# A change to a kernel

A Trainium2 kernel in Tile. Each change is traced through the code before it is run; then its result is given, and at the end why.

## The inputs

From the reference program:

~~~python
D_MODEL = 1024
BATCH = 1
SEQ = 512
DEPTH = 2
DEC_BATCH = 8
DEC_SEQ = 8
PAST_LEN = 1024
PAGE_SIZE = 128
N_EVEN = (DEPTH + 1) // 2
N_ODD = DEPTH // 2
A_WIDTH = D_MODEL // 2
CHUNK = 128
A_GROUPS = 4
A_GROUP_DIM = A_WIDTH // A_GROUPS
B_HEADS = 4
B_QK_DIM = 64
B_V_DIM = 2 * B_QK_DIM
B_WIDTH = B_HEADS * B_V_DIM
IN_EVEN_WIDTH = 2 * A_WIDTH + 2 * B_HEADS * 2 * B_QK_DIM + B_WIDTH
Q_BLOCK = 128
SCALE = B_QK_DIM ** -0.5
SSM_GROUP = 16
SSM_GROUPS = D_MODEL // SSM_GROUP
SSM_STATE = 64
D_FF = ((8 * D_MODEL // 3 + 255) // 256) * 256
EPS = 1e-6
kernel_name = 'hybrid_sgu_diffattn_s5_step'
_first_inputs = setup_inputs
_narrow_inputs = setup_inputs
~~~

The reference program's inputs, by name, type and shape:

~~~text
x_prompt: float32 [1, 512, 1024]
x_sample: float32 [8, 8, 1024]
cache_k: float32 [1, 80, 128, 4, 128]
cache_v: float32 [1, 80, 128, 4, 128]
page_table: int32 [8, 8]
state_ssm_re: float32 [1, 8, 64, 64]
state_ssm_im: float32 [1, 8, 64, 64]
norm_mix: float32 [2, 1024]
norm_ffn: float32 [2, 1024]
norm_final: float32 [1024]
w_in_even: float32 [1, 1024, 2560]
w_out_even: float32 [1, 1024, 1024]
sgu_norm: float32 [1, 512]
sgu_w: float32 [1, 4, 128, 128]
sgu_b: float32 [1, 4, 128]
lambda_q1: float32 [1, 64]
lambda_k1: float32 [1, 64]
lambda_q2: float32 [1, 64]
lambda_k2: float32 [1, 64]
attn_subln: float32 [1, 128]
ssm_a_re: float32 [1, 64, 64]
ssm_a_im: float32 [1, 64, 64]
ssm_log_dt: float32 [1, 64]
ssm_b_re: float32 [1, 64, 64, 16]
ssm_b_im: float32 [1, 64, 64, 16]
ssm_c_re: float32 [1, 64, 16, 64]
ssm_c_im: float32 [1, 64, 16, 64]
ssm_d: float32 [1, 1024]
w_glu: float32 [1, 1024, 2048]
b_glu: float32 [1, 2048]
w_ffn_in: float32 [2, 1024, 5632]
w_ffn_out: float32 [2, 2816, 1024]
~~~

## The kernel

This version passes the check below. Parts that the changes do not touch are left out, as marked.

~~~python
import math
from contextlib import ExitStack
import concourse.bass as bass
import concourse.tile as tile
from concourse import mybir
from concourse._compat import with_exitstack
from concourse.masks import make_identity
F32 = mybir.dt.float32
F32R = mybir.dt.float32r
I32 = mybir.dt.int32
AF = mybir.ActivationFunctionType
ALU = mybir.AluOpType
AX = mybir.AxisListType
P = 128
NT = 576
NP = 512
HF = 288
DM = 1024
KD = 8
FF = 2816
NF = 22
# ... lines 22 to 29 stand in the diff
        self.sides = []
    def add(self, gen, pace):
        s = [gen, pace, 0.0]
        self.sides.append(s)
        return s
    def tick(self, amount=1.0):
        for s in list(self.sides):
            s[2] += s[1] * amount
            while s[2] >= 1.0 and s in self.sides:
                s[2] -= 1.0
                self.step(s)
    def step(self, s):
        try:
# ... lines 43 to 48 stand in the diff
            for s in todo:
                if s in self.sides:
                    self.step(s)
@with_exitstack
def kernel_body(ctx, tc, I, O, stop=None, dbg=None):
    nc = tc.nc
    V, A, G, PE, SP = nc.vector, nc.scalar, nc.gpsimd, nc.tensor, nc.sync
    cp = ctx.enter_context(tc.tile_pool(name="cp", bufs=1))
    wr = ctx.enter_context(tc.tile_pool(name="wr", bufs=NWR))
    wh = ctx.enter_context(tc.tile_pool(name="wh", bufs=2))
    ring = ctx.enter_context(tc.tile_pool(name="ring", bufs=NR))
    ap = ctx.enter_context(tc.tile_pool(name="ap", bufs=NA))
    pg = ctx.enter_context(tc.tile_pool(name="pg", bufs=NPG))
# ... lines 62 to 67 left out
    def nm(s):
        cnt[0] += 1
        return f"{s}_{cnt[0]}"
    def blk(name, shape=(P, NT), dt=F32):
        return ring.tile(list(shape), dt, tag="ring", name=nm(name))
    def ablk(name, shape=(P, NT), dt=F32):
        return ap.tile(list(shape), dt, tag="ap", name=nm(name))
    def small(name, n, dt=F32):
        return sm.tile([P, n], dt, tag=f"sm{n}", name=nm(name))
    def bank(name, shape=(P, 512)):
        return ps.tile(list(shape), F32, tag="bank", name=nm(name))
    def mbank(name):
        return pm.tile([P, 512], F32, tag="mm", name=nm(name))
    def const(name, shape, dt=F32):
        return cp.tile(list(shape), dt, tag=name, name=name)
    def half(t, hf):
        return t[:, HF * hf:HF * hf + HF]
    def h2(t):
        return t.rearrange("p (h c) -> p h c", h=2)
    def f32(t):
        return t.bitcast(F32)
    drv = Driver()
    ident = const("ident", [P, P])
    make_identity(nc, ident)
# ... lines 92 to 98 stand in the diff
        r0 += n
    NV = r0
    vps = bank("vps")
# ... lines 102 to 109 stand in the diff
            n = P if i < 4 else 64
            src = I["x_prompt"][0, P * i:P * i + P] if i < 4 else I["x_sample"].rearrange("b t d -> (b t) d")
            xt[i][hf] = blk("xt", (P, 512))
            SP.dma_start(out=xt[i][hf][0:n], in_=src[:, 512 * hf:512 * hf + 512])
    def rsqrt(v, n, parts=P):
        ii = small("rsi", n, I32)[0:parts]
        V.tensor_scalar(ii, v.bitcast(I32), 1, None, op0=ALU.logical_shift_right)
# ... lines 117 to 130 left out
    def bcast_rows(rstd):
        pb = [bank("rbp"), bank("rbq")]
        rb = rp.tile([P, NT], F32, tag="rb", name=nm("rb"))
# ... lines 134 to 144 left out
    def split(src, scale=None):
        hi = blk("hi", dt=F32R)
        lo = blk("lo", dt=F32R)
        if scale is None:
            A.copy(hi, src)
            V.tensor_tensor(lo, src, f32(hi), op=ALU.subtract)
        else:
            A.activation(hi, src, AF.Copy, scale=scale)
            V.scalar_tensor_tensor(lo, src, scale, f32(hi), op0=ALU.mult, op1=ALU.subtract)
        return hi, lo
    units = []
    def unit(pairs, nk, body, key=None):
        units.append(dict(w=pairs, nk=nk, body=body))
# ... lines 158 to 167 left out
    def wsplit(raw, nk, o, lo_eng=None):
        hi = wh.tile([P, 8, P], F32R, tag="wh", name=nm("wh"))
        lo = wh.tile([P, 8, P], F32R, tag="wl", name=nm("wl"))
        src = raw[:, 0:nk, o:o + P]
# ... lines 172 to 174 left out
    def unit_mm(hl, xs, nk, evac, kmajor):
        hi, lo = hl
# ... lines 177 to 200 left out
    class Stream:
        def __init__(self):
# ... lines 203 to 205 left out
            self.done = 0
        def push(self, parts, nk, xs, evac, kmajor=False):
            ld = dict(load=parts, lnk=nk)
            for j in range(2):
                self.q.append(dict(ld=ld, j=j, nk=nk, xs=xs, evac=evac[j], km=kmajor and j == 0))
        def prefetch(self):
            while self.nl < len(self.q) and self.nl < self.done + 2 * NWR:
# ... lines 213 to 216 left out
            while self.nsp < len(self.q) and self.nsp < self.done + 2:
                u = self.q[self.nsp]
                u["hl"] = wsplit(u["ld"]["raw"], u["nk"], P * u["j"], G if self.nsp < 2 else None)
                self.nsp += 1
        def run(self, upto):
            while self.done < upto:
                self.prefetch()
                u = self.q[self.done]
                for _ in unit_mm(u["hl"], u["xs"], u["nk"], u["evac"], u["km"]):
                    drv.tick()
                self.done += 1
    W = Stream()
    w_in = I["w_in_even"][0]
    gx = [None] * KD
    qT = [None] * 4
    kT = [None] * 4
# ... lines 233 to 243 stand in the diff
               kmajor=(dst is qT and j == 0))
    for dst, c0 in ((qT, 1024), (kT, 1536), (vbT, 2048), (vT, 512), (uT, 0)):
        for j in range(2):
            push_in(dst, c0, j)
    W.prefetch()
    dX = [dp.tile([P, NT], F32, name=f"dX{k}") for k in range(KD)]
    ssq0 = small("ssq0", 10)
    V.memset(ssq0, 0.0)
    for hf in range(2):
        for i in range(5):
            n = P if i < 4 else 64
            junk = blk("junk", (P, 512))
            A.activation(junk[0:n], xt[i][hf][0:n], AF.Square, accum_out=ssq0[0:n, 2 * i + hf:2 * i + hf + 1])
    for k in range(KD):
        hf, c = k // 4, (k % 4) * P
        pa, pb = (bank("xT"), bank("xU")) if k % 2 == 0 else (mbank("xT"), bank("xU"))
        for i in range(4):
            PE.transpose(pa[:, P * i:P * i + P], xt[i][hf][:, c:c + P], ident)
        PE.transpose(pb[:, 0:64], xt[4][hf][0:64, c:c + P], ident[0:64, 0:64])
        hi = blk("gxh", dt=F32R)
        lo = blk("gxl", dt=F32R)
        x0 = blk("x")
        gk = g_mix0[:, k:k + 1]
        for pt, cs in ((pa, slice(0, NP)), (pb[:, 0:64], slice(NP, NT))):
            A.activation(hi[:, cs], pt, AF.Copy, scale=gk)
            V.scalar_tensor_tensor(lo[:, cs], pt, gk, f32(hi[:, cs]), op0=ALU.mult, op1=ALU.subtract)
            V.tensor_copy(x0[:, cs], pt)
        A.dma_start(out=dX[k], in_=x0)
        gx[k] = (hi, lo)
    class Stat0:
        rb = None
        def steps(self):
            yield
            s5 = small("s5", 5)
            V.tensor_reduce(s5, ssq0.rearrange("p (i h) -> p i h", h=2), axis=AX.X, op=ALU.add)
# ... lines 279 to 282 left out
        def start(self):
            self.gen = drv.add(self.steps(), 1.0)
        def need(self):
            if self.rb is None:
                drv.drain(self.gen)
# ... lines 288 to 290 left out
    def rows_out(srcT, h, po, smp):
        tp = bank("rows")
        for i in range(4):
            PE.transpose(tp[:, P * i:P * i + P], srcT[h][:, P * i:P * i + P], ident)
        tq = bank("rowt")
        PE.transpose(tq[0:64, 0:P], srcT[h][:, NP:NT], ident)
        t = blk("rows", (P, 4, P))
        A.copy(t, tp.rearrange("p (i d) -> p i d", i=4))
        V.tensor_copy(smp[:, h, :], tq[0:64, 0:P])
        SP.dma_start(out=po[0, 0].rearrange("(i p) h d -> h p i d", p=P)[h], in_=t)
        return t
# ... lines 302 to 307 stand in the diff
        V.tensor_copy(smp["kn"][:, h, :], kT[h][:, NP:NT])
        rows_out(kT, h, O[2], smp["ks"])
# ... lines 310 to 323 stand in the diff
    A.dma_start(out=sub_b, in_=I["attn_subln"][0:1].partition_broadcast(P).rearrange("p o d -> p (o d)"))
    lamt = blk("lamt", (P, 256))
    for n, key in enumerate(("lambda_q1", "lambda_k1", "lambda_q2", "lambda_k2")):
        A.dma_start(out=lamt[:, 64 * n:64 * n + 64], in_=I[key][0:1].partition_broadcast(P).rearrange("p o d -> p (o d)"))
    sgw = blk("sgw", (P, 4, P))
    A.dma_start(out=sgw, in_=I["sgu_w"][0].rearrange("g t s -> t g s"))
    ptt = blk("ptt", (P, 64, 2), I32)
    A.dma_start(out=ptt, in_=I["page_table"].rearrange("a b -> (a b)").bitcast(I32)
                .rearrange("(n two) -> n two", two=2).partition_broadcast(P))
# ... lines 333 to 336 left out
    lams = const("lams", [P, 4])
    V.tensor_reduce(lams[:, 0:2], lamp.rearrange("p (a c) -> p a c", a=2), axis=AX.X, op=ALU.add)
    A.activation(lams[:, 0:2], lams[:, 0:2], AF.Exp)
    V.scalar_tensor_tensor(lams[:, 2:3], lams[:, 0:1], LAM0, lams[:, 1:2], op0=ALU.add, op1=ALU.subtract)
    V.tensor_scalar(lams[:, 3:4], lams[:, 2:3], -1.0, None, op0=ALU.mult)
    neglam = lams[:, 3:4]
    V.tensor_scalar(sub_b, sub_b, 1.0 - LAM0, None, op0=ALU.mult)
    cmask = const("cmask", [P, P])
    G.memset(cmask, 0.0)
    G.affine_select(out=cmask, in_=cmask, compare_op=ALU.is_ge, fill=-1e30, base=0, pattern=[[-1, P]], channel_multiplier=1)
    wps = bank("wps")
    for g in range(4):
        PE.transpose(wps[:, P * g:P * g + P], sgw[:, g, :], ident)
    WT = blk("WT", (P, 4, P))
    A.copy(WT, wps.rearrange("p (g t) -> p g t", g=4))
    G.affine_select(out=WT, in_=WT, compare_op=ALU.is_ge, fill=0.0, base=0, pattern=[[0, 4], [1, P]], channel_multiplier=-1)
# ... lines 353 to 367 left out
    G.iota(coli, pattern=[[1, P]], base=0, channel_multiplier=0)
# ... lines 369 to 379 left out
    G.iota(mtmp2[:, 0:112], pattern=[[0, 14], [1, 8]], base=0, channel_multiplier=0)
# ... lines 381 to 384 left out
    V.tensor_scalar(maskw.rearrange("p a b -> p (a b)"), maskw.rearrange("p a b -> p (a b)"), 1.0, 1e30,
                    op0=ALU.subtract, op1=ALU.mult)
    pidx = const("pidx", [P, 64], I32)
    V.scalar_tensor_tensor(pidx, ptt[:, :, 0], P, ri[:, 0:1].to_broadcast([P, 64]), op0=ALU.mult, op1=ALU.add)
    bmask = const("bmask", [64, 8, 8])
    bm1 = small("bm1", P, I32)
    G.iota(bm1[0:64, 0:64], pattern=[[1, 8], [0, 8]], base=0, channel_multiplier=0)
# ... lines 392 to 397 left out
    V.tensor_scalar(bmask.rearrange("p a b -> p (a b)"), bm4[0:64, 0:64], bm3[0:64, 0:1], None, op0=ALU.is_equal)
    w8 = blk("w8", (8, 4, 8, 8))
    V.tensor_copy(w8, WT[0:8, :, 0:8].unsqueeze(2).to_broadcast([8, 4, 8, 8]))
    r8 = const("r8", [8, 8, 8])
    V.tensor_copy(r8, ident[0:8, 0:8].unsqueeze(1).to_broadcast([8, 8, 8]))
    bps = bank("bps")
    PE.matmul(bps[0:64, 0:256], lhsT=r8.rearrange("p a b -> p (a b)"), rhs=w8.rearrange("p g a b -> p (g a b)"), start=True, stop=True)
# ... lines 405 to 412 stand in the diff
            es = []
            sums = small("sums", 2)
            for e in range(2):
                sp = bank("S")
                PE.matmul(sp[:, 0:n], lhsT=qT[h][64 * e:64 * e + 64, P * i:P * i + P],
                          rhs=kT[h][64 * e:64 * e + 64, 0:n], start=True, stop=True)
                V.tensor_tensor(sp[:, n - P:n], sp[:, n - P:n], cmask, op=ALU.add)
                m = small("m", 1)
                V.reduce_max(m, sp[:, 0:n], axis=AX.X)
# ... lines 422 to 424 left out
                A.activation(p[:, 0:n], sp[:, 0:n], AF.Exp, bias=nmx, scale=0.125, accum_out=sums[:, e:e + 1])
                es.append(p)
            return es, sums
        def weights(i, es, sums):
# ... lines 429 to 434 left out
            tp = bank("AT")
            for j in range(i + 1):
                PE.transpose(tp[:, P * j:P * j + P], es[0][:, P * j:P * j + P], ident)
            at = blk("at", (P, 512))
            A.copy(at[:, 0:n], tp[:, 0:n])
            return at
        def values(h, i, at, o):
            op = bank("O")
            for j in range(i + 1):
                PE.matmul(op[:, 0:P], lhsT=at[:, P * j:P * j + P], rhs=Vh[h][:, j, :],
                          start=(j == 0), stop=(j == i))
            V.tensor_copy(o[:, P * i:P * i + P], op[:, 0:P])
        def normed(h, o):
            sq = blk("osq", (P, 512))
            G.tensor_tensor(sq, o, o, op=ALU.mult)
            ss = small("oss", 4)
            V.tensor_reduce(ss, sq.rearrange("p (i d) -> p i d", i=4), axis=AX.X, op=ALU.add)
            r = rstd_from(ss, 4, P)
            o4 = o.rearrange("p (i d) -> p i d", i=4)
            V.tensor_tensor(o4, o4, sub_b.unsqueeze(1).to_broadcast([P, 4, P]), op=ALU.mult)
            V.tensor_tensor(o4, o4, r.unsqueeze(2).to_broadcast([P, 4, P]), op=ALU.mult)
        def out(h, o):
# ... lines 457 to 464 stand in the diff
            if t < len(todo):
                pr[t] = probs(*todo[t])
                yield
            if 0 <= t - 1 < len(todo):
                at[t - 1] = weights(todo[t - 1][1], *pr.pop(t - 1))
                yield
            if 0 <= t - 2 < len(todo):
# ... lines 472 to 477 stand in the diff
                yield
            if 0 <= t - 4 < len(todo) and todo[t - 4][1] == 3:
                h = todo[t - 4][0]
                out(h, o.pop(h))
                yield
    def sample_attn():
        Qz = [ablk("Qz", (P, 2, NB, 32)) for _ in range(2)]
        for t in Qz:
            G.memset(t, 0.0)
        for h in range(4):
            for e in range(2):
                for par in range(2):
                    dst = Qz[h // 2][64 * e:64 * e + 64, h % 2, :, 16 * par + 8 * e:16 * par + 8 * e + 8]
                    dst = dst.rearrange("p (bp two) q -> p bp two q", two=2)[:, :, par, :]
                    src = qT[h][64 * e:64 * e + 64, NP:NT].rearrange("p (bp two q) -> p bp two q", two=2, q=8)[:, :, par, :]
                    V.tensor_copy(dst, src)
        OS = [ablk("OS", (P, 4, P)) for _ in range(2)]
        atn = ablk("atn", (64, 4, 80))
# ... lines 496 to 535 stand in the diff
            for b2 in range(2):
                for h in range(4):
                    PE.matmul(sp[32 * h:32 * h + 32, 0:64], lhsT=Qz[h // 2][:, h % 2, 2 * bp + b2, :], rhs=kn[:, h, :],
                              start=(b2 == 0), stop=(b2 == 1), tile_position=(0, 32 * h))
            sn = small("sn", 64)
            V.tensor_tensor(sn, sp[:, 0:64], maskw[:, 6 - 2 * bp:14 - 2 * bp, :].rearrange("p a b -> p (a b)"), op=ALU.add)
            V.reduce_max(mx[:, 2:3], sn, axis=AX.X)
            nmx = small("nmx", 1)
            V.reduce_max(nmx, mx, axis=AX.X)
            V.tensor_scalar(nmx, nmx, -0.125, None, op0=ALU.mult)
            sums = small("ssum", 3)
            for c in range(2):
                A.activation(S[c], S[c], AF.Exp, bias=nmx, scale=0.125, accum_out=sums[:, c:c + 1])
            A.activation(sn, sn, AF.Exp, bias=nmx, scale=0.125, accum_out=sums[:, 2:3])
            yield
            st = small("st", 1)
            V.tensor_reduce(st, sums, axis=AX.X, op=ALU.add)
            rc = small("src", 1)
            V.reciprocal(rc, st)
            V.tensor_tensor(rc, rc, sgn, op=ALU.mult)
            C = small("C", 64)
            V.tensor_scalar(C, csel, rc, None, op0=ALU.mult)
            yield
            tp = bank("satp")
            for c in range(8):
# ... lines 561 to 658 stand in the diff
        def __init__(self):
            self.acc = rp.tile([P, 640], F32, tag="acc", name=nm("acc"))
            G.memset(self.acc[:, NT:640], 0.0)
            self.n = 0
            self.rb = None
            self.gen = None
        def add(self, x):
            if self.n == 0:
                A.activation(self.acc[:, 0:NT], x, AF.Square)
            else:
                q = blk("sq")
                A.activation(q, x, AF.Square)
                G.tensor_tensor(self.acc[:, 0:NT], self.acc[:, 0:NT], q, op=ALU.add)
            self.n += 1
        def tm(self):
            pb = bank("ssq")
            for i in range(5):
                PE.matmul(pb[:, i:i + 1], lhsT=self.acc[:, P * i:P * i + P], rhs=ones[:, 0:1], start=True, stop=True)
            return rstd_from(pb[:, 0:5], 5, DM)
# ... lines 678 to 683 left out
        def start(self):
            self.gen = drv.add(self.steps(), 1.0)
        def need(self):
            if self.rb is None:
                drv.drain(self.gen)
# ... lines 689 to 700 left out
    def ev_o(m):
        def f(hf, pt):
# ... lines 703 to 708 left out
            gx1[m] = split(x1[m], g_ffn0[:, m:m + 1])
            st1.add(x1[m])
        return f
    xs_a, xs_o = [None] * 4, [None] * 4
    for mp in range(4):
        W.push([(w_out, 0, 256 * mp, 256)], 4, xs_a, [ev_a(2 * mp), ev_a(2 * mp + 1)])
    for mp in range(4):
        W.push([(w_out, 4, 256 * mp, 256)], 4, xs_o, [ev_o(2 * mp), ev_o(2 * mp + 1)])
    def side(gen, pace):
# ... lines 718 to 739 stand in the diff
        tc.keep_in_program_order(SP.dma_start(out=xa[m], in_=dX[m]))
# ... lines 741 to 748 stand in the diff
            dbg(f"aoh{j}", ao[j][0])
            dbg(f"aol{j}", ao[j][1])
    if stop == "p2":
        return
    W.run(36)
    if stop == "p3":
# ... lines 755 to 757 left out
    def push_ffn(l, gx, stat, xin, ev_last):
        wi, wo = I["w_ffn_in"][l], I["w_ffn_out"][l]
        cur = list(xin)
        nxt = {}
        for pi, (f0, nf) in enumerate(FPARTS):
            hs = [None] * nf
            sg = {}
            def ev_gate(f, sg=sg):
                def fn(hf, pt):
                    if hf == 0:
                        sg[f] = blk("tg")
                    t = sg[f]
# ... lines 770 to 773 left out
            def ev_up(f, hs=hs, sg=sg):
                def fn(hf, pt):
# ... lines 776 to 779 left out
                    if hf == 1:
                        V.tensor_tensor(t, t, sg.pop(f), op=ALU.mult)
                        hs[f] = split(t)
# ... lines 783 to 796 left out
            for f in range(nf):
                W.push([(wi, 0, P * (f0 + f), P), (wi, 0, FF + P * (f0 + f), P)], KD, gx, [ev_gate(f), ev_up(f)], kmajor=(f0 + f == 0))
            for mp in range(4):
                W.push([(wo, f0, 256 * mp, 256)], nf, hs, [ev(2 * mp), ev(2 * mp + 1)])
    dG = [dp.tile([P, 8, P], F32, name=f"dG{k}") for k in range(KD)]
    dF = [dp.tile([P, 8, P], F32, name=f"dF{k}") for k in range(KD)]
    dZ = [dp.tile([8, 16, 240], F32, name=f"dZ{k}") for k in range(KD)]
# ... lines 804 to 810 stand in the diff
        V.tensor_scalar(dst, dst, MAGIC, None, op0=ALU.subtract)
    def expf(dst, src):
        n = 64
        xb = ablk("exb", (P, 9, 64))
        xi = iter(range(9))
        def small(name, n, dt=F32):
            t = xb[:, next(xi), :]
            return t if dt == F32 else t.bitcast(dt)
        x = small("ex", n)
        V.tensor_scalar(x, src, -87.0, 88.0, op0=ALU.max, op1=ALU.min)
# ... lines 821 to 829 left out
        V.tensor_scalar(p, p, 1.0, None, op0=ALU.add)
        qi = small("eqi", n, I32)
        V.tensor_scalar(qi, q, 127.0, None, op0=ALU.add)
        V.tensor_scalar(qi, qi, 23, None, op0=ALU.logical_shift_left)
        V.tensor_tensor(dst, p, qi.bitcast(F32), op=ALU.mult)
    def sincos(sd, cd, th):
        n = 64
        xb = [ablk("scb", (P, 9, 64)) for _ in range(2)]
# ... lines 838 to 854 left out
        V.tensor_tensor(sn, sn, m, op=ALU.mult)
# ... lines 856 to 858 left out
        V.tensor_tensor(z, r, r, op=ALU.mult)
        t = small("stt", n)
        V.tensor_scalar(t, z, -1.9515295891e-4, 8.3321608736e-3, op0=ALU.mult, op1=ALU.add)
        V.tensor_tensor(t, t, z, op=ALU.mult)
        V.scalar_tensor_tensor(t, t, -1.6666654611e-1, z, op0=ALU.add, op1=ALU.mult)
        si = small("ssi", n)
        V.scalar_tensor_tensor(si, t, 1.0, r, op0=ALU.add, op1=ALU.mult)
        u = small("suu", n)
        V.tensor_scalar(u, z, 2.443315711809948e-5, -1.388731625493765e-3, op0=ALU.mult, op1=ALU.add)
        V.tensor_tensor(u, u, z, op=ALU.mult)
# ... lines 869 to 871 left out
        V.tensor_scalar(ci, u, 1.0, None, op0=ALU.add)
        w = small("sww", n)
        V.tensor_tensor(sd, si, cn, op=ALU.mult)
        V.tensor_tensor(w, ci, sn, op=ALU.mult)
        V.tensor_tensor(sd, sd, w, op=ALU.add)
        w2 = small("sw2", n)
        V.tensor_tensor(cd, ci, cn, op=ALU.mult)
        V.tensor_tensor(w2, si, sn, op=ALU.mult)
        V.tensor_tensor(cd, cd, w2, op=ALU.subtract)
# ... lines 881 to 889 left out
    def s5_prep():
# ... lines 891 to 894 left out
        A.dma_start(out=ast[:, 3, 0:1], in_=I["ssm_log_dt"][0].unsqueeze(1))
# ... lines 896 to 905 left out
        tp = bank("aT")
# ... lines 907 to 912 left out
        V.tensor_tensor(th, aim, dt, op=ALU.mult)
        V.tensor_tensor(t0, are, dt, op=ALU.mult)
# ... lines 915 to 926 left out
        for lo, n, by in ((1, 1, 1), (1, 2, 2), (1, 4, 4)):
# ... lines 928 to 933 left out
        V.tensor_tensor(t0, are, are, op=ALU.mult)
        V.tensor_tensor(t1, aim, aim, op=ALU.mult)
        V.tensor_tensor(t0, t0, t1, op=ALU.add)
        V.reciprocal(t1, t0)
        V.tensor_scalar(t2, PU[0][:, 1, :], 1.0, None, op0=ALU.subtract)
        V.tensor_tensor(t0, t2, are, op=ALU.mult)
        V.tensor_tensor(t3, PU[1][:, 1, :], aim, op=ALU.mult)
        V.tensor_tensor(t0, t0, t3, op=ALU.add)
        V.tensor_tensor(fr, t0, t1, op=ALU.mult)
        V.tensor_tensor(t0, PU[1][:, 1, :], are, op=ALU.mult)
        V.tensor_tensor(t3, t2, aim, op=ALU.mult)
        V.tensor_tensor(t0, t0, t3, op=ALU.subtract)
        V.tensor_tensor(fi, t0, t1, op=ALU.mult)
        V.tensor_tensor(e8, er, er, op=ALU.mult)
        V.tensor_tensor(e8, e8, e8, op=ALU.mult)
        V.tensor_tensor(e8, e8, e8, op=ALU.mult)
# ... lines 950 to 982 left out
        for kk in range(4):
            tb = [ablk("tab", (P, 8, 64)) for _ in range(2)]
            G.memset(tb[0][:, :, 0:1], 1.0)
            G.memset(tb[1][:, :, 0:1], 0.0)
            for i in range(6):
                n = 1 << i
                tmp = [c[:, 0:8 * n].rearrange("p (a n) -> p a n", a=8) for c in ct]
                bw = [wp[c][:, i, 8 * kk:8 * kk + 8].unsqueeze(2).to_broadcast([P, 8, n]) for c in range(2)]
                cmul(G, tb[0][:, :, n:2 * n], tb[1][:, :, n:2 * n], tb[0][:, :, 0:n], tb[1][:, :, 0:n], bw[0], bw[1], tmp)
                yield
            for c in range(2):
                SP.dma_start(out=dT[kk][:, c, :], in_=tb[c].rearrange("p a n -> p (a n)"))
        def load_bc(hf):
            br = ablk("braw", (P, 32, 16))
            for c, key in enumerate(("ssm_b_re", "ssm_b_im")):
                SP.dma_start(out=br[64 * c:64 * c + 64], in_=I[key][0, 32 * hf:32 * hf + 32].rearrange("g p c -> p g c"))
            cs_ = ablk("cst", (P, 4, P))
            for c, key in enumerate(("ssm_c_re", "ssm_c_im")):
                SP.dma_start(out=cs_[:, :, 64 * c:64 * c + 64],
                             in_=I[key][0, 32 * hf:32 * hf + 32].rearrange("(k g) c p -> (g c) k p", k=4))
            return br, cs_
        dq = ablk("dq", (P, KD, 2, 16))
        for q in range(4):
            A.dma_start(out=dq[32 * q:32 * q + 32],
                        in_=I["ssm_d"][0].rearrange("(k par pr c) -> pr k par c", k=8, par=2, pr=4)[q].partition_broadcast(32))
# ... lines 1008 to 1014 stand in the diff
        for q in range(1, 4):
            V.tensor_copy(eye16[32 * q:32 * q + 32, :], ident[0:32, 0:16])
        dq3 = dq.rearrange("p k par c -> p (k par) c")
        V.tensor_tensor(dq3, dq3, eye16.unsqueeze(1).to_broadcast([P, 16, 16]), op=ALU.mult)
        for k in range(KD):
            if k % 4 == 0:
# ... lines 1021 to 1023 left out
            pk = ablk("pk", (P, 4, 8, 16))
            by0, tt, Cx, Cy = (pk[:, c] for c in range(4))
            pb = ablk("pb", (P, 17, 16))
            Bx, By = pb[:, 0:9], pb[:, 9:17]
            V.tensor_scalar(by0[0:64], br[64:128], -1.0, None, op0=ALU.mult)
            V.tensor_copy(by0[64:128], br[0:64])
            frb = fr[:, g0:g0 + 8].unsqueeze(2).to_broadcast([P, 8, 16])
            fib = fi[:, g0:g0 + 8].unsqueeze(2).to_broadcast([P, 8, 16])
# ... lines 1032 to 1037 left out
            tp = bank("cT")
            PE.transpose(tp[:, 0:P], cst[:, k % 4, :], ident)
# ... lines 1040 to 1046 left out
            for hh in range(2):
                gs = slice(g0 + 4 * hh, g0 + 4 * hh + 4)
                js = slice(4 * hh, 4 * hh + 4)
                def outer(E1, E2, nd, X, Y, PWr, PWi, name):
# ... lines 1051 to 1055 left out
                    E2.tensor_tensor(t, Y[:, js, :].unsqueeze(2).to_broadcast(sh),
                                     PWi[:, 0:nd, gs].rearrange("p d g -> p g d").unsqueeze(3).to_broadcast(sh), op=ALU.mult)
                    V.tensor_tensor(f, f, t, op=ALU.add)
                    return f
                f = outer(V, G, 9, Cx, Cy, PU[0], PU[1], "Fn")
                SP.dma_start(out=dF[k][:, js, :], in_=f[:, :, 1:9, :].rearrange("p g d c -> p g (d c)"))
                gn = outer(V, G, 8, Bx, By, PU[0], PU[1], "Gn")
                yield
                for q in range(4):
                    j = 4 * hh + q
                    PE.matmul(kp[32 * q:32 * q + 32, hh, :], lhsT=Bx[:, j:j + 2, :].rearrange("p g c -> p (g c)"),
                              rhs=f[:, q, 0:8, :].rearrange("p d c -> p (d c)"), start=True, stop=True, tile_position=(0, 32 * q))
                tp = bank("gT")
                for q in range(4):
                    PE.transpose(tp[:, P * q:P * q + P], gn[:, q, :, :].rearrange("p d c -> p (d c)"), ident)
                gt = ablk("gt", (P, 4, P))
                A.copy(gt, tp.rearrange("p (g c) -> p g c", g=4))
                SP.dma_start(out=dG[k][:, js, :], in_=gt)
                yield
            kr = ablk("kr", (P, 2, P))
            A.copy(kr, kp)
            V.tensor_tensor(kr[:, :, 0:16], kr[:, :, 0:16], dq[:, k, :, :], op=ALU.add)
            for q in range(4):
                SP.dma_start(out=dZ[k].rearrange("(par pr) c n -> pr c par n", par=2)[q][:, :, 112:240], in_=kr[32 * q:32 * q + 16])
            yield
            for t in range(8):
                SP.dma_start(out=dL[k][16 * t:16 * t + 16], in_=dZ[k][:, :, 16 * t:16 * t + P].rearrange("g c n -> c g n"))
            yield
# ... lines 1084 to 1092 stand in the diff
        n = x2[m]
        V.tensor_tensor(half(n, hf), pt, half(xold, hf), op=ALU.add)
        if hf == 0:
            return
        xg = blk("xg")
        A.activation(xg, n, AF.Copy, scale=g_mix1[:, m:m + 1])
        st2.add(n)
        drv.add(u_steps(m, xg), 1.0)
    def u_steps(m, xg):
# ... lines 1102 to 1104 left out
        for hf in range(2):
            tp = bank("uT1")
            for t in range(4):
                tau = 7 - 4 * hf - t
                PE.transpose(tp[0:NCH, P * t:P * t + P], xg[:, NCH * tau:NCH * tau + NCH], ident)
            src = tp[0:NCH].rearrange("p (t j c) -> p j t c", t=4, j=8)
            for jh in range(2):
                V.tensor_copy(Tm[jh][:, :, 4 * hf:4 * hf + 4, :], src[:, 4 * jh:4 * jh + 4])
        yield
        u = blk("U", (P, 8, NCH))
        for jh in range(2):
            tp = bank("uT2")
            for q in range(4):
                PE.transpose(tp[:, NCH * q:NCH * q + NCH], Tm[jh][:, q, :, :].rearrange("p t c -> p (t c)"), ident[0:NCH, 0:NCH])
            A.copy(u[:, 4 * jh:4 * jh + 4, :], tp[:, 0:HF].rearrange("p (q n) -> p q n", q=4))
        U[m] = u
    n0 = len(W.q)
    push_ffn(0, gx1, st1, x1, ev_x2)
    st1.start()
    W.run(n0 + 4)
    prep = drv.add(s5_prep(), 0.4)
    W.run(len(W.q))
    drv.drain()
    if stop == "p4":
# ... lines 1129 to 1141 stand in the diff
    n0 = len(W.q)
    st3 = Stat()
    zs = {}
    def ev_z2(m):
        def f(hf, pt):
            if hf == 0:
                zs[m] = blk("z2")
            A.activation(half(zs[m], hf), pt, AF.Sigmoid, bias=b_glu[:, 8 + m:9 + m])
        return f
    def ev_z1(m):
        def f(hf, pt):
            t = zs[m]
            V.scalar_tensor_tensor(half(t, hf), pt, b_glu[:, m:m + 1], half(t, hf), op0=ALU.add, op1=ALU.mult)
# ... lines 1155 to 1157 left out
            V.tensor_tensor(x3[m], x2[m], zs.pop(m), op=ALU.add)
            gx3[m] = split(x3[m], g_ffn1[:, m:m + 1])
            st3.add(x3[m])
        return f
    for m in range(KD):
        W.push([(I["w_glu"][0], 0, DM + P * m, P), (I["w_glu"][0], 0, P * m, P)], KD, yg, [ev_z2(m), ev_z1(m)], kmajor=(m == 0))
    tabs = {}
    par = {}
    def s5_load(k):
        def pair(src, name):
# ... lines 1168 to 1180 left out
    def s5_v(k):
        u = U[k]
        V.tensor_tensor(u, u, ru.unsqueeze(1).to_broadcast([P, 8, NCH]), op=ALU.mult)
        gk = par[k][0]
        vp = [mbank("vp") for _ in range(2)]
# ... lines 1186 to 1229 left out
    def s5_y(k, x2k):
# ... lines 1231 to 1237 left out
        for jh in range(2):
            src = yp[jh][0:NCH].rearrange("p (j t c) -> p t j c", j=4, t=8)
# ... lines 1240 to 1244 left out
        for hf in range(2):
# ... lines 1246 to 1252 left out
    vts, xs_, yss = {}, {}, {}
# ... lines 1254 to 1278 left out
        V.tensor_tensor(t1, t1, vs, op=ALU.add)
# ... lines 1280 to 1288 left out
        tp = bank("sendT")
# ... lines 1290 to 1295 left out
        tp = bank("finT")
# ... lines 1297 to 1302 left out
    if stop == "p5":
        drv.drain()
        return
    W.run(len(W.q))
    if stop == "p6":
        drv.drain()
# ... lines 1309 to 1314 left out
    def fin_steps(m, xg):
        yield
        yield
        tp, tq = bank("foT"), bank("foS")
# ... lines 1319 to 1335 left out
        A.activation(xg, n, AF.Copy, scale=g_fin[:, m:m + 1])
# ... lines 1337 to 1341 left out
    drv.drain()
# ... lines 1343 to 1349 left out
        SP.dma_start(out=O[0][0].rearrange("(i p) d -> p i d", p=P)[:, :, P * m:P * m + P], in_=yo[m])
    for hf in range(2):
        V.tensor_scalar(yso[hf], yso[hf], r4[0:64, 4:5], None, op0=ALU.mult)
        SP.dma_start(out=O[1].rearrange("b t d -> (b t) d")[:, 512 * hf:512 * hf + 512], in_=yso[hf].rearrange("p a c -> p (a c)"))
# ... lines 1354 to 1366 left out
def kernel(**inputs):
# ... lines 1368 to 1374 left out
    for name in _INS:
        a = _np.ascontiguousarray(inputs[name])
        if a.dtype.kind in "iu":
            a = a.astype(_np.int64)
        arrays[f"in_{name}_dram"] = a
        args.append(nc.dram_tensor(f"in_{name}_dram", a.shape, _mybir.dt.from_np(a.dtype), kind="ExternalInput").ap())
    for i, (shape, dtype) in enumerate(_OUTS):
        dt = _mybir.dt.from_np(_np.dtype(dtype))
        args.append(nc.dram_tensor(f"out_{i}_dram", shape, dt, kind="ExternalOutput").ap())
# ... lines 1384 to 1387 left out
~~~

## The check

Each version is built for the chip and then run in the instruction-level simulator with its race detector on. The run must end, and the outputs must be finite and agree with the reference within bounds. A version can fail by a data race, a semaphore race, a deadlock, NaN or inf, wrong values, a read of memory that it has not written, or a refusal by the build. The simulator fills memory that was never written with NaN and refuses most reads of bytes that still belong to an earlier tile. Tile gives a tile its slot at its first write; tiles of one tag take their slots in the order in which the code first writes them, while other ready work may be reordered; a deadlock over slots is found when the kernel is built.

## Change 1, to the kernel above

~~~diff
--- before.py
+++ after.py
@@ -22,8 +22,8 @@
 EPS = 1e-6
 NB = 8
 NCH = 72
-NR, NA, NPG, NWR = 42, 19, 6, 2
-SP0, SP1 = 1.4, 1.2
+NR, NA, NPG, NWR = 44, 19, 6, 2
+SP0, SP1, SP2, SP3 = 1.9, 1.0, 1.0, 1.0
 FPARTS = ((0, 6), (6, 6), (12, 6), (18, 4))
 class Driver:
     def __init__(self):
@@ -43,6 +43,9 @@
             next(s[0])
         except StopIteration:
             self.sides.remove(s)
+    def until(self, which):
+        while which in self.sides:
+            self.tick()
     def drain(self, *which):
         todo = [s for s in self.sides if not which or s in which]
         while any(s in self.sides for s in todo):
@@ -92,7 +95,8 @@
     ones = const("ones", [P, P])
     G.memset(ones, 1.0)
     vstage = blk("vstage", (P, 512))
-    vecs = [(I["norm_mix"], 16), (I["norm_ffn"], 16), (I["norm_final"].unsqueeze(0), 8), (I["b_glu"], 16)]
+    vecs = [(I["norm_mix"], 16), (I["norm_ffn"], 16), (I["norm_final"].unsqueeze(0), 8), (I["b_glu"], 16),
+            (I["sgu_norm"], 4)]
     r0 = 0
     for v, n in vecs:
         A.dma_start(out=vstage[r0:r0 + n, 0:P], in_=v.rearrange("l (k p) -> (l k) p", p=P))
@@ -102,8 +106,8 @@
     PE.transpose(vps[:, 0:NV], vstage[0:NV, 0:P], ident[0:NV, 0:NV])
     gcol = const("gcol", [P, NV])
     V.tensor_copy(gcol, vps[:, 0:NV])
-    g_mix0, g_mix1, g_ffn0, g_ffn1, g_fin, b_glu = (gcol[:, o:o + n] for o, n in
-                                                    ((0, 8), (8, 8), (16, 8), (24, 8), (32, 8), (40, 16)))
+    g_mix0, g_mix1, g_ffn0, g_ffn1, g_fin, b_glu, g_sgu = (gcol[:, o:o + n] for o, n in
+                                                    ((0, 8), (8, 8), (16, 8), (24, 8), (32, 8), (40, 16), (56, 4)))
     xt = [[None, None] for _ in range(5)]
     for hf in range(2):
         for i in range(5):
@@ -233,11 +237,14 @@
     vbT = [None] * 4
     vT = [None] * 4
     uT = [None] * 4
+    after = {}
     def ev_scaled(dst, i):
         def f(hf, pt):
             if hf == 0:
                 dst[i] = blk("proj")
             V.tensor_tensor(half(dst[i], hf), pt, half(st0.need(), hf), op=ALU.mult)
+            if hf == 1 and id(dst) in after:
+                drv.add(after[id(dst)](i), 1.0)
         return f
     def push_in(dst, c0, j):
         W.push([(w_in, 0, c0 + 256 * j, 256)], KD, gx, [ev_scaled(dst, 2 * j), ev_scaled(dst, 2 * j + 1)],
@@ -302,6 +309,7 @@
     Vh = [None] * 4
     smp = {}
     def krows(h):
+        yield
         if h == 0:
             smp["kn"] = ablk("kn", (P, 4, 64))
             smp["ks"] = ablk("ks", (64, 4, P))
@@ -310,14 +318,15 @@
         if h == 3:
             SP.dma_start(out=O[4][0].rearrange("b t h d -> (b t) h d"), in_=smp["ks"])
     def vrows(h):
+        yield
         if h == 0:
             smp["Vs"] = ablk("Vs", (64, 4, P))
         Vh[h] = rows_out(vbT, h, O[3], smp["Vs"])
         if h == 3:
             SP.dma_start(out=O[5][0].rearrange("b t h d -> (b t) h d"), in_=smp["Vs"])
             smp["done"] = True
-    sgn_b = blk("sgn_b", (P, 512))
-    A.dma_start(out=sgn_b, in_=I["sgu_norm"][0:1].partition_broadcast(P).rearrange("p o d -> p (o d)"))
+    after[id(kT)] = krows
+    after[id(vbT)] = vrows
     sb_b = blk("sb_b", (P, 4, P))
     A.dma_start(out=sb_b, in_=I["sgu_b"][0:1].partition_broadcast(P).rearrange("p o g t -> p (o g) t"))
     sub_b = const("sub_b", [P, P])
@@ -405,8 +414,21 @@
     BD = blk("BD", (64, 4, 64))
     V.tensor_tensor(BD, bps[0:64, 0:256].rearrange("p (g c) -> p g c", g=4),
                     bmask.rearrange("p a b -> p (a b)").unsqueeze(1).to_broadcast([64, 4, 64]), op=ALU.mult)
-    oT = [None] * 4
     ao = [None] * 8
+    def split_to(h, cols, src):
+        if ao[4 + h] is None:
+            ao[4 + h] = (blk("hi", dt=F32R), blk("lo", dt=F32R))
+        hi, lo = (t[:, cols] for t in ao[4 + h])
+        if cols.start:
+            hi, lo = (t.rearrange("p (bp two q) -> p bp two q", bp=2, two=2) for t in (hi, lo))
+            for b2 in range(2):
+                sv = src.rearrange("p (bp two c) -> p bp two c", bp=2, two=2)[:, :, b2, 32 * h + 8 * b2:32 * h + 8 * b2 + 8]
+                V.tensor_copy(hi[:, :, b2, :], sv)
+                V.tensor_tensor(lo[:, :, b2, :], sv, f32(hi[:, :, b2, :]), op=ALU.subtract)
+        else:
+            A.copy(hi, src)
+            V.tensor_tensor(lo, src, f32(hi), op=ALU.subtract)
+        return ao[4 + h]
     def prompt_attn(heads):
         def probs(h, i):
             n = P * (i + 1)
@@ -457,8 +479,7 @@
             tp = bank("oTp")
             for i in range(4):
                 PE.transpose(tp[:, P * i:P * i + P], o[:, P * i:P * i + P], ident)
-            oT[h] = blk("oT")
-            A.copy(oT[h][:, 0:NP], tp)
+            ao[4 + h] = split_to(h, slice(0, NP), tp)
         todo = [(h, i) for h in heads for i in range(4)]
         pr, at, o = {}, {}, {}
         for t in range(len(todo) + 6):
@@ -472,6 +493,8 @@
                 h, i = todo[t - 2]
                 if i == 0:
                     o[h] = blk("o", (P, 512))
+                while Vh[h] is None:
+                    yield
                 values(h, i, at.pop(t - 2), o[h])
                 if i == 3:
                     normed(h, o[h])
@@ -496,40 +519,60 @@
         G.memset(atn, 0.0)
         ckr = I["cache_k"][0].rearrange("n t h d -> (n t) (h d)")
         cvr = I["cache_v"][0].rearrange("n t h d -> (n t) (h d)")
-        def gather(src, b, j, name):
-            t = pg.tile([P, 512], F32, tag="pg", name=nm(name))
+        def gather(src, b, j):
+            t = pg.tile([P, 512], F32, tag="pg", name=nm("pg"))
             G.indirect_dma_start(out=t, out_offset=None, in_=src,
                                  in_offset=bass.IndirectOffsetOnAxis(ap=pidx[:, 8 * b + j:8 * b + j + 1], axis=0))
             return t
-        for bp in range(4):
+        order = [("K", 0), ("K", 1), ("V", 0), ("K", 2), ("V", 1), ("K", 3), ("V", 2), ("V", 3)]
+        todo = []
+        for kind, bp in order:
+            if kind == "K":
+                todo += [(ckr, 2 * bp + b2, 4 * c + j) for c in range(2) for j in range(4) for b2 in range(2)]
+            else:
+                todo += [(cvr, 2 * bp + b2, j) for b2 in range(2) for j in range(8)]
+        ahead = []
+        def page():
+            while todo and len(ahead) < NPG - 1:
+                ahead.append(gather(*todo.pop(0)))
+            return ahead.pop(0)
+        sc, at, side_ = {}, {}, []
+        def side_step():
+            if side_:
+                try:
+                    next(side_[0])
+                except StopIteration:
+                    side_.pop(0)
+        def keys(bp):
             S = []
             mx = small("mx", 3)
             for c in range(2):
                 sp = bank("ssc")
-                for b2 in range(2):
-                    b = 2 * bp + b2
-                    pages = [gather(ckr, b, 4 * c + j, "kpg") for j in range(4)]
-                    KT = []
-                    for h in range(4):
+                for j in range(4):
+                    for b2 in range(2):
+                        pgt = page()
                         tp = bank("ktp")
-                        for j in range(4):
-                            PE.transpose(tp[:, P * j:P * j + P], pages[j][:, P * h:P * h + P], ident)
+                        for h in range(4):
+                            PE.transpose(tp[:, P * h:P * h + P], pgt[:, P * h:P * h + P], ident)
                         kt = ablk("kt", (P, 512))
-                        if h % 2 == 0:
+                        if b2 == 0:
                             A.copy(kt, tp)
                         else:
                             V.tensor_copy(kt, tp)
-                        KT.append(kt)
                         yield
-                    for h in range(4):
-                        PE.matmul(sp[32 * h:32 * h + 32, :], lhsT=Qz[h // 2][:, h % 2, b, :], rhs=KT[h],
-                                  start=(b2 == 0), stop=(b2 == 1), tile_position=(0, 32 * h))
-                    yield
+                        for h in range(4):
+                            PE.matmul(sp[32 * h:32 * h + 32, P * j:P * j + P], lhsT=Qz[h // 2][:, h % 2, 2 * bp + b2, :],
+                                      rhs=kt[:, P * h:P * h + P], start=(b2 == 0), stop=(b2 == 1), tile_position=(0, 32 * h))
+                    side_step()
                 V.reduce_max(mx[:, c:c + 1], sp, axis=AX.X)
                 s = ablk("S", (P, 512))
                 A.copy(s, sp)
                 S.append(s)
-            while kT[3] is None or "kn" not in smp:
+            sc[bp] = (S, mx)
+            side_.append(soft(bp))
+        def soft(bp):
+            S, mx = sc.pop(bp)
+            while "kn" not in smp or kT[3] is None:
                 yield
             kn = smp["kn"]
             sp = bank("ssn")
@@ -561,98 +604,130 @@
                 PE.matmul(tp[:, 64 * c:64 * c + 64], lhsT=S[c // 4][:, P * (c % 4):P * (c % 4) + P], rhs=C, start=True, stop=True)
                 if c == 3:
                     yield
-            at = ablk("sat")
-            G.memset(at[:, 512:528], 0.0)
-            A.copy(at[:, 0:512], tp)
+            w = ablk("sat")
+            G.memset(w[:, 512:528], 0.0)
+            A.copy(w[:, 0:512], tp)
+            at[bp] = w
             tp = bank("satn")
             PE.matmul(tp[0:64, 0:64], lhsT=sn, rhs=C, start=True, stop=True)
             V.tensor_copy(atn[:, bp, 0:64], tp[0:64, 0:64])
-            yield
+        def values(bp):
+            while bp not in at:
+                side_step()
+                yield
+            w = at.pop(bp)
             for b2 in range(2):
                 b = 2 * bp + b2
                 ob = bank("so")
                 for j in range(8):
-                    vp = gather(cvr, b, j, "vpg")
+                    vp = page()
                     for h in range(4):
-                        PE.matmul(ob[32 * h:32 * h + 32, 0:P], lhsT=at[:, 64 * j + 16 * h:64 * j + 16 * h + 32],
+                        PE.matmul(ob[32 * h:32 * h + 32, 0:P], lhsT=w[:, 64 * j + 16 * h:64 * j + 16 * h + 32],
                                   rhs=vp[:, P * h:P * h + P], start=(j == 0), stop=(j == 7), tile_position=(0, 32 * h))
                     if j % 2 == 1:
-                        yield
+                        side_step()
+                    yield
                 A.copy(OS[b // 4][:, b % 4, :], ob[:, 0:P])
+            if bp % 2 == 1:
+                side_.append(finish(bp // 2))
+        def finish(n):
+            while "done" not in smp:
                 yield
-        while "done" not in smp:
-            yield
-        Vs = smp["Vs"]
-        for n in range(2):
+            o = OS[n]
             ob = bank("son")
             for j in range(4):
                 b = 4 * n + j
                 for h in range(4):
                     PE.matmul(ob[32 * h:32 * h + 32, P * j:P * j + P], lhsT=atn[:, b // 2, 16 * h:16 * h + 32],
-                              rhs=Vs[:, h, :], start=True, stop=True, tile_position=(0, 32 * h))
-            V.tensor_tensor(OS[n].rearrange("p a b -> p (a b)"), OS[n].rearrange("p a b -> p (a b)"), ob, op=ALU.add)
-            yield
-        for o in OS:
+                              rhs=smp["Vs"][:, h, :], start=True, stop=True, tile_position=(0, 32 * h))
+                if j == 1:
+                    yield
+            V.tensor_tensor(o.rearrange("p a b -> p (a b)"), o.rearrange("p a b -> p (a b)"), ob, op=ALU.add)
+            yield
             sq = ablk("osq", (P, 4, P))
             G.tensor_tensor(sq, o, o, op=ALU.mult)
             ss = small("oss", 4)
             V.tensor_reduce(ss, sq, axis=AX.X, op=ALU.add)
+            G.tensor_tensor(o, o, sub_b.unsqueeze(1).to_broadcast([P, 4, P]), op=ALU.mult)
             r = rstd_from(ss, 4, P)
-            G.tensor_tensor(o, o, sub_b.unsqueeze(1).to_broadcast([P, 4, P]), op=ALU.mult)
             V.tensor_tensor(o, o, r.unsqueeze(2).to_broadcast([P, 4, P]), op=ALU.mult)
             yield
-        while oT[3] is None:
-            yield
-        for n, o in enumerate(OS):
+            yield
             tp = bank("soT")
             for j in range(4):
                 PE.transpose(tp[:, P * j:P * j + P], o[:, j, :], ident)
             for h in range(4):
-                for b2 in range(2):
-                    src = tp.rearrange("p (bp two c) -> p bp two c", bp=2, two=2)[:, :, b2, 32 * h + 8 * b2:32 * h + 8 * b2 + 8]
-                    dst = oT[h][:, NP + 32 * n:NP + 32 * n + 32].rearrange("p (bp two q) -> p bp two q", bp=2, two=2)[:, :, b2, :]
-                    V.tensor_copy(dst, src)
+                split_to(h, slice(NP + 32 * n, NP + 32 * n + 32), tp)
+        for kind, bp in order:
+            yield from (keys if kind == "K" else values)(bp)
+        while side_:
+            side_step()
             yield
     vn = []
+    vsp = []
+    def v_rows(f):
+        if f == 0:
+            vsp.append(blk("vns", (64, 4, P)))
+            vsp.append(bank("vss"))
+        yield
+        gv = vT[f]
+        A.activation(gv, gv, AF.Gelu_apprx_tanh)
+        sq = blk("vsq")
+        A.activation(sq, gv, AF.Square)
+        yield
+        yield
+        tp, tq = bank("vtm"), bank("vts")
+        for i in range(4):
+            PE.transpose(tp[:, P * i:P * i + P], gv[:, P * i:P * i + P], ident)
+        PE.transpose(tq[0:64, 0:P], gv[:, NP:NT], ident)
+        for i in range(5):
+            n = P if i < 4 else 64
+            PE.matmul(vsp[1][0:n, 8 * f + i:8 * f + i + 1], lhsT=sq[:, P * i:P * i + n], rhs=ones[:, 0:1], start=True, stop=True)
+        t = blk("vn", (P, 4, P))
+        V.tensor_copy(t, tp.rearrange("p (i d) -> p i d", i=4))
+        A.copy(vsp[0][:, f, :], tq[0:64, 0:P])
+        vn.append(t)
     def v_norm():
-        gv = vT
-        for f in range(4):
-            A.activation(gv[f], vT[f], AF.Gelu_apprx_tanh)
+        while len(vn) < 4:
+            yield
         ss = small("vss", 5)
         V.memset(ss, 0.0)
-        for i in range(5):
-            n = P if i < 4 else 64
-            tp = bank("vtm")
-            for f in range(4):
-                PE.transpose(tp[0:n, P * f:P * f + P], gv[f][:, P * i:P * i + n], ident)
-            t = blk("vn", (P, 512))
-            V.tensor_copy(t[0:n], tp[0:n])
-            junk = blk("junk", (P, 512))
-            A.activation(junk[0:n], tp[0:n], AF.Square, accum_out=ss[0:n, i:i + 1])
-            vn.append(t)
-            yield
+        V.tensor_reduce(ss[:, 0:4], vsp[1][:, 0:32].rearrange("p (f i) -> p i f", f=4)[:, 0:4], axis=AX.X, op=ALU.add)
+        V.tensor_reduce(ss[0:64, 4:5], vsp[1][0:64, 0:32].rearrange("p (f i) -> p i f", f=4)[:, 4:5], axis=AX.X, op=ALU.add)
         r = rstd_from(ss, 5, 512)
-        for i in range(5):
-            n = P if i < 4 else 64
-            V.scalar_tensor_tensor(vn[i][0:n], vn[i][0:n], r[0:n, i:i + 1], sgn_b[0:n], op0=ALU.mult, op1=ALU.mult)
-            yield
-        SP.dma_start(out=O[6][0].rearrange("b t d -> (b t) d"), in_=vn[4][0:64])
-    def sgu():
+        V.tensor_scalar(vsp[0], vsp[0], r[0:64, 4:5], None, op0=ALU.mult)
+        for f in range(4):
+            V.tensor_tensor(vn[f], vn[f], r[:, 0:4].unsqueeze(2).to_broadcast([P, 4, P]), op=ALU.mult)
+            yield
+        yield from mix()
+        sgn_b = blk("sgn_b", (64, 512))
+        A.dma_start(out=sgn_b, in_=I["sgu_norm"][0:1].partition_broadcast(64).rearrange("p o d -> p (o d)"))
+        V.tensor_tensor(sgn_b, sgn_b, vsp[0].rearrange("p f d -> p (f d)"), op=ALU.mult)
+        SP.dma_start(out=O[6][0].rearrange("b t d -> (b t) d"), in_=sgn_b)
+    after[id(vT)] = v_rows
+    mixed = [None] * 4
+    def mix():
         for g in range(4):
-            u = uT[g]
-            A.activation(u, u, AF.Gelu_apprx_tanh)
             pa, pb = bank("sg"), bank("sh")
             for i in range(4):
-                PE.matmul(pa[:, P * i:P * i + P], lhsT=vn[i][:, P * g:P * g + P], rhs=WT[:, g, :], start=True, stop=True)
-            PE.matmul(pb[:, 0:64], lhsT=vn[4][0:64, P * g:P * g + P], rhs=BD[:, g, :], start=True, stop=True)
+                PE.matmul(pa[:, P * i:P * i + P], lhsT=vn[g][:, i, :], rhs=WT[:, g, :], start=True, stop=True)
+            PE.matmul(pb[:, 0:64], lhsT=vsp[0][:, g, :], rhs=BD[:, g, :], start=True, stop=True)
             t = blk("sgt")
-            V.tensor_tensor(t[:, 0:NP].rearrange("p (n t) -> p n t", n=4), pa.rearrange("p (n t) -> p n t", n=4),
-                            sb_b[:, g, :].unsqueeze(1).to_broadcast([P, 4, P]), op=ALU.add)
-            V.tensor_tensor(t[:, NP:NT].rearrange("p (n t) -> p n t", n=8), pb[:, 0:64].rearrange("p (n t) -> p n t", n=8),
-                            sb_b[:, g, 0:8].unsqueeze(1).to_broadcast([P, 8, 8]), op=ALU.add)
-            V.tensor_tensor(t, t, u, op=ALU.mult)
-            ao[g] = split(t)
-            yield
+            sg = g_sgu[:, g:g + 1]
+            V.scalar_tensor_tensor(t[:, 0:NP].rearrange("p (n t) -> p n t", n=4), pa.rearrange("p (n t) -> p n t", n=4), sg,
+                                   sb_b[:, g, :].unsqueeze(1).to_broadcast([P, 4, P]), op0=ALU.mult, op1=ALU.add)
+            V.scalar_tensor_tensor(t[:, NP:NT].rearrange("p (n t) -> p n t", n=8), pb[:, 0:64].rearrange("p (n t) -> p n t", n=8), sg,
+                                   sb_b[:, g, 0:8].unsqueeze(1).to_broadcast([P, 8, 8]), op0=ALU.mult, op1=ALU.add)
+            mixed[g] = t
+            yield
+    def gate(g):
+        while mixed[g] is None:
+            yield
+        u, t = uT[g], mixed[g]
+        A.activation(u, u, AF.Gelu_apprx_tanh)
+        V.tensor_tensor(t, t, u, op=ALU.mult)
+        ao[g] = split(t)
+    after[id(uT)] = gate
     def nat_view(t):
         return t.rearrange("p (h n t) -> p h n t", h=2, t=8)
     class Stat:
@@ -718,22 +793,13 @@
         return drv.add(gen, pace)
     W.run(4)
     samp = side(sample_attn(), SP0)
-    W.run(8)
-    for h in range(4):
-        krows(h)
     W.run(10)
-    for h in (0, 1):
-        vrows(h)
     pat = side(prompt_attn((0, 1, 2, 3)), SP1)
-    W.run(12)
-    for h in (2, 3):
-        vrows(h)
     W.run(16)
-    vno = side(v_norm(), 0.5)
+    vno = side(v_norm(), SP2)
     W.run(20)
-    drv.drain(vno)
-    sg = side(sgu(), 1.0)
-    drv.drain(sg)
+    while None in ao[0:4]:
+        drv.tick()
     xs_a[:] = ao[0:4]
     for m in range(KD):
         xa[m] = blk("xa")
@@ -741,8 +807,6 @@
         if m % 2 == 1:
             W.run(20 + m + 1)
     drv.drain()
-    for h in range(4):
-        ao[4 + h] = split(oT[h])
     xs_o[:] = ao[4:8]
     if dbg and stop == "p2":
         for j in range(8):
@@ -804,7 +868,7 @@
     dL = [dp.tile([P, 8, P], F32, name=f"dL{k}") for k in range(KD)]
     dT = [dp.tile([P, 2, 512], F32, name=f"dT{k}") for k in range(4)]
     pp8 = const("pp8", [P, 3, 32])
-    x2i = const("x2i", [P, NB, 64])
+    s5c = {}
     MAGIC = 12582912.0
     def rnd(dst, src, scale):
         V.tensor_scalar(dst, src, scale, MAGIC, op0=ALU.mult, op1=ALU.add)
@@ -1008,7 +1072,8 @@
         tp = bank("s0T")
         for i in range(4):
             PE.transpose(tp[:, P * i:P * i + P], s0st[:, i, :], ident)
-        V.tensor_copy(x2i.rearrange("p b g -> p (b g)"), tp)
+        s5c["x2i"] = ablk("x2i", (P, NB, 64))
+        V.tensor_copy(s5c["x2i"].rearrange("p b g -> p (b g)"), tp)
         yield
         eye16 = ablk("eye16", (P, 16))
         V.tensor_copy(eye16, ident[:, 0:16])
@@ -1084,9 +1149,6 @@
     x2 = [None] * KD
     U = [None] * KD
     st2 = Stat()
-    win = const("win", [P, 240])
-    G.memset(win, 0.0)
-    G.memset(win[:, 112:128], 1.0)
     def ev_x2(m, hf, pt, xold):
         if hf == 0:
             x2[m] = newx()
@@ -1129,13 +1191,17 @@
         for j in range(8):
             dbg(f"x{j}", x2[j])
         return
+    win = blk("win", (P, 240))
+    V.memset(win, 0.0)
+    V.memset(win[:, 112:128], 1.0)
     rp_ps = bank("ru")
     for t in range(8):
         PE.matmul(rp_ps[:, 0:NCH], lhsT=win[:, 16 * t:16 * t + P], rhs=st2.acc[:, NCH * t:NCH * t + NCH],
                   start=(t == 0), stop=(t == 7))
     ru = rstd_from(rp_ps[:, 0:NCH], NCH, DM)
     fin = const("fin", [P, 64])
-    vs = const("vs", [P, 2, 32, 8])
+    vs = ablk("vs", (P, 2, 32, 8))
+    x2i = s5c["x2i"]
     yg = [None] * KD
     x3 = [None] * KD
     gx3 = [None] * KD
~~~

### Trace

1. The hunks in diff order.
 - Constants: NR 42 to 44, SP0 1.4 to 1.9, SP1 1.2 to 1.0, SP2 and SP3 added.
 - `Driver.until`: added.
 - `vecs` gains `sgu_norm`; `gcol` grows 56 to 60 columns, with a new view `g_sgu`.
 - `after` map: `ev_scaled` now adds a side generator at `hf == 1`.
 - `krows` and `vrows` become generators that yield first; both are registered in `after`; `sgn_b` moves.
 - `split_to`: writes `ao[4+h]` in column pieces (ring tag); `oT` goes.
 - `prompt_attn`: waits on `Vh[h]`.
 - `sample_attn`: rewritten as `keys`, `soft`, `values`, `finish`, with `page` on tag pg.
 - v path: `v_rows`, `v_norm`, `mix`, `gate`; bank `vss` is held long.
 - Main sequence: synchronous `krows(h)` and `vrows(h)` calls and the drains of `vno` and `sg` go.
 - S5: `x2i` and `vs` move to tag ap, `win` to ring.

2. Space. The ring grows by 2 × 576 × 4 = 4608 bytes per partition and `gcol`, with its padding, by 32. The removed constants are `x2i` 2048, `vs` 2048 and `win` 960, which is 5056. The net is 416 bytes fewer, so SBUF does not overflow from this.

3. Constants in `gcol`. The rows are 16+16+8+16+4 = 60, and `g_sgu` sits at offset 56, length 4. `vstage` has 128 rows and the transpose uses `0:NV`. All 60 rows are written before the transpose. Closed.

4. Page order. Are pages consumed in the order gathered? `todo` for K runs c, j, b2, and `keys` runs c, j, b2. For V it runs b2, j, and so does `values`. Both follow `order`. `page` keeps at most 5 in `ahead`, then pops one, against 6 slots. At the end `todo` is empty and `ahead` still supplies the last pops. 64 K pages and 64 V pages match the loops. Closed.

5. PSUM groups in `ssc`. Per quadrant and 128-column piece, `start=(b2 == 0)` is followed by `stop=(b2 == 1)` before the next j starts. The Trainium skill's PSUM page says a first matmul clears the flags of the bank in the quadrant written, but not the data. Earlier pieces are complete by then, so nothing is lost. In `vss` every matmul is a single start-and-stop write, and the second reduce reads only rows 0:64 of i = 4. Closed.

6. `split_to` operands. `V.tensor_tensor(lo..., sv, f32(hi...))` has one PSUM input, which the PSUM page allows. Columns 0:512 come from `out`, and 512:544 and 544:576 from `finish(0)` and `finish(1)`. Each is written before `xs_o[:] = ao[4:8]`, because `drv.drain()` comes first. Closed.

7. Who writes `kn` before `soft` reads it? Before the change, `W.run(8)` was followed by `for h in range(4): krows(h)` with no tick inside that loop, so no generator could run between head 0 and head 3. The test `kT[3] is None or "kn" not in smp` was then enough. Now each head's copy `V.tensor_copy(smp["kn"][:, h, :], kT[h][:, NP:NT])` sits in a side generator. Does the same test still imply that `kn[:, 3, :]` is written?

8. The two facts tested are set early. `smp["kn"]` appears when `krows(0)` takes its second step, soon after unit 4. `kT[3]` is set in unit 7 by `dst[i] = blk("proj")` at `hf == 0`. `krows(3)` is only added at `hf == 1`, and its first step does nothing but `yield`. Its copy therefore comes on its second step, two ticks later at pace 1.0. `samp` was added after `W.run(4)`, so in `list(self.sides)` it stands ahead of `krows(3)`.

9. By hand, in the tightest form, with no tick between the two halves. Tick one: `samp` takes 1 or 2 steps at pace 1.9, then `krows(3)` yields. Tick two: `samp` takes its steps first, then `krows(3)` copies. At least three `samp` steps fall inside the window. In `keys(1)` a `side_step()` occurs once per pair of b2 yields, and in `values(0)` once per waiting step, so at least one `side_step` falls inside. Ticks between the halves only widen it.

10. Is `soft(0)` queued by then? `keys(0)` has 16 yields, and `samp` starts at unit 4. At 1.9 steps per tick, about 9 ticks finish it. Units 4 to 6 and half of 7 supply 3.5 units of ticks, so about three ticks per unit suffice. The yield lines of `unit_mm` are left out; with two halves of eight k-tiles and split operands, fewer than three per unit would be unusual. If it holds, `soft(0)` is polling when the window opens.

11. Then `soft(0)` passes the test and emits `rhs=kn[:, h, :]` for h = 0..3. Columns h = 3 of `kn` have no write in program order ahead of this read. Tile orders accesses by the traced order, so the later copy follows the read and cannot feed it. The matmul reads bytes of the slot that are unwritten or left by an earlier ap tile.

12. Does the analogous `finish` test hold? `smp["done"]` is set as the last line of `vrows(3)`, and the four `vrows` start in head order, so it does. The `Vh[h]` wait is likewise on the result itself.

13. Ring pressure. Near unit 17 the live tiles include gx 16, qT 4, kT 4, Vh 4, vn 4, up to 4 uT, sb_b, WT, BD and vns: about 40 of 44, plus prompt transients, less those of finished heads. A slot deadlock is possible, but the count depends on unseen pacing.

14. Forecast: the certain-looking fault is the read of head 3's `kn` columns ahead of their write, subject only to the tick count. A ring deadlock found at build stands second. The run should stop on a read of unwritten or stale bytes.

Verdict before the run: it reads memory that it has not written, or goes out of bounds (chance of passing: 21 in 100).

### Result

The version read memory that it had not written, or went out of bounds.

~~~text
RuntimeError: Attempt to read data for sbuf tensor kn_183_955 (id: 156) accessed memory that's uninitialized
~~~

## Trying a fix

Steps 7, 8 and 11 found this fault: `kn_183_955` (id 156) is the `smp["kn"]` tile, which `soft` reads before `krows(3)` copies in head 3. A flag set by `krows(3)` after that copy must replace the early tests; `finish` already waits on such a flag.

~~~diff
--- before.py
+++ after.py
@@ -318,4 +318,5 @@
         if h == 3:
             SP.dma_start(out=O[4][0].rearrange("b t h d -> (b t) h d"), in_=smp["ks"])
+            smp["kdone"] = True
     def vrows(h):
         yield
@@ -573,5 +574,5 @@
         def soft(bp):
             S, mx = sc.pop(bp)
-            while "kn" not in smp or kT[3] is None:
+            while "kdone" not in smp:
                 yield
             kn = smp["kn"]
~~~

The four `krows` start in head order at one pace, so `kdone` follows all four copies and the matmuls over `kn` come after them. The failing version had already passed the build, which makes a slot deadlock less likely, but a later `soft(0)` shifts the order of bank, ap and small tiles. The read may also have hidden a later fault in the rewritten sample or v path. A pass is more likely than not. Chance of passing: 77 in 100.

The patched version passed the check.

The patched version passed, so `soft` no longer reads `kn` ahead of head 3's copy, and no slot deadlock or later fault showed; it was not run on a chip. The patch cures the fault. It gives up only the early start of `soft(0)`: `krows` has no yield after its copy, so `kdone` could equally stand right after it and would hold nothing back less.

## Why change 1 failed

The deciding rule, that a read needs a write traced earlier, comes from the code and the message. In the previous kernel the four `krows(h)` calls ran in a plain loop without a tick, so no generator saw a partial `kn` and the same guard sufficed. A chip (not run) would be harmed: by the code, whatever bytes the slot held would enter the sample scores.

The trace in hindsight. The forecast was right. Steps 7 to 9 decided it, and they hold: two ticks at 1.9 give `samp` three or four steps before the copy, with a `side_step` at least every second one. Step 10 rested on the left-out yields of `unit_mm` for its "fewer than three per unit would be unusual"; the message confirms that `soft` passed the guard in time. Step 13 also rested on unseen pacing. Its ring deadlock did not occur: the build finished, and the patched version keeps the same ring code.

To carry over. When straight-line calls become generators, recheck every polling condition that stood for their completion: a dictionary entry or list slot set at allocation does not show that the last piece has been written.
